# A change to a kernel

A Trainium2 kernel in raw Bass. Each change is traced through the code before it is run; then its result is given, and at the end why.

## The inputs

From the reference program:

~~~python
D_MODEL = 1024
BATCH = 1
SEQ = 512
DEPTH = 2
HEAD_DIM = 64
ROPE_DIMS = HEAD_DIM // 4
ROPE_THETA = 500000.0
Q_BLOCK = 128
CONV_W = 3
CONV_WIDTH = 512
DIFF_HEADS = 4
DIFF_V_DIM = 2 * HEAD_DIM
NSA_HEADS = 8
NSA_GROUPS = 2
NSA_HPG = NSA_HEADS // NSA_GROUPS
CMP_BLOCK = 32
CMP_STRIDE = 16
SEL_BLOCK = 64
SEL_TOPK = 16
N_LOCAL_SEL = 2
WINDOW = 512
PHI_HIDDEN = 128
BRANCH_WIDTH = 512
N_BRANCHES = 3
D_FF = 2816
ALPHA = (2 * DEPTH) ** 0.25
BETA = (8 * DEPTH) ** -0.25
LN_EPS = 1e-5
NEG = -1e30
BIG = 1e30
COL_SIZES = (CONV_WIDTH, CONV_WIDTH, CONV_WIDTH,
             DIFF_HEADS * 2 * HEAD_DIM, DIFF_HEADS * 2 * HEAD_DIM, DIFF_HEADS * DIFF_V_DIM,
             NSA_HEADS * HEAD_DIM, 6 * NSA_GROUPS * HEAD_DIM, N_BRANCHES * NSA_HEADS,
             N_BRANCHES * D_MODEL)
D_IN = sum(COL_SIZES)
SPLIT_POINTS = tuple(int(c) for c in np.cumsum(COL_SIZES)[:-1])
N_MIXERS = 2
N_A_LAYERS = (DEPTH + 1) // 2
N_B_LAYERS = DEPTH // 2
RMS_EPS = 1e-6
def setup_inputs(seed=0):
    out = dict(first_inputs(seed))
    for name, value in second_inputs(seed + 1).items():
        if name != "x":
            out[name + "_2"] = value
    return out
def setup_inputs(seed=0):
    import zlib
    import numpy as np
    out = dict(_drawn_inputs(seed))
    spreads = {}
    factors = {'diff_lambda': 2.957,
     'diff_subln': 6.569,
     'ffn_conv_b': 3.234,
     'a_gate_b_2': 8.0,
     'b_w1_2': 8.0,
     'b_w2_2': 8.0,
     'b_a0_2': 3.055,
     'b_a1_2': 3.023,
     'b_a2_2': 3.154,
     'b_gn_b_2': 8.0,
     'nsa_cmp_pos': 4.416,
     'a_conv_b_2': 3.256,
     'a_b_out_2': 3.48}
    for name, (base, spread) in spreads.items():
        noise = np.random.default_rng([zlib.crc32(name.encode()), seed]).standard_normal(out[name].shape)
        drawn = base * np.exp(spread * noise) if base else spread * noise
        out[name] = __import__('jax').numpy.asarray(drawn.astype(out[name].dtype))
    for name, factor in factors.items():
        out[name] = (out[name] * factor).astype(out[name].dtype)
    return out
~~~

## The kernel

This version passes the check below. Parts that the changes do not touch are left out, as marked.

~~~python
import concourse.bass as bass
from concourse import mybir
from concourse.alu_op_type import AluOpType as ALU
from contextlib import ExitStack
import math
import numpy as np
F32 = mybir.dt.float32
F32R = mybir.dt.float32r
ACT = mybir.ActivationFunctionType
AXX = mybir.AxisListType.X
P = 128
S = 512
D = 1024
KT = D // P
ST = S // P
DEPTH = 2
# ... lines 17 to 24 left out
FT = DFF // P
ALPHA = (2 * DEPTH) ** 0.25
# ... lines 27 to 29 left out
RING = 4
CHUNK = 8 * P
C_Z, C_DV, C_VSG, C_PHI, C_MERGE, C_WO, C_UP, C_DOWN = 28, 4, 4, 4, 36, 8, 2 * FT, 24
B_Z = 0
B_VSG = B_Z + C_Z
B_DV = B_VSG + C_VSG
B_PHI = B_DV + C_DV // 2
B_DV2 = B_PHI + C_PHI
B_MERGE = B_DV2 + C_DV // 2
B_WO = B_MERGE + C_MERGE
B_UP = B_WO + C_WO
B_DOWN = B_UP + C_UP
CPL = B_DOWN + C_DOWN
# ... lines 43 to 62 left out
MH, MT = 4, 2
# ... lines 64 to 76 left out
B_LRU = DEPTH * CPL
# ... lines 78 to 87 left out
SPL = CPL - C_PHI
def n_split(c):
    if c < CPL:
        return c if c <= B_PHI else c - C_PHI
    return DEPTH * SPL + sum(min(max(c - b, 0), n) for b, n in SPLIT_RUNS)
# ... lines 93 to 119 left out
def build(nc, a, out, stop=None):
    ctx = ExitStack()
    with ctx:
        def sb(name, shape, dt=F32):
            return ctx.enter_context(nc.sbuf_tensor(name, shape, dt))
        def sem(name):
            return ctx.enter_context(nc.semaphore(name))
        ps = ctx.enter_context(nc.psum_tensor("ps", [P, 8, 512], F32))
# ... lines 128 to 134 left out
        def over(name, first, n, dt=F32):
# ... lines 136 to 138 left out
        X, XL = over("X", 0, KT), over("X_lo", 0, KT, F32R)
        AH = over("source_hi", 8, KT, F32R)
        XH, XHF = AH, AH.bitcast(F32)
# ... lines 142 to 148 left out
        def tiles(*parts):
# ... lines 150 to 154 left out
        YH = tiles(over("Y_hi_a", 28, 4, F32R), over("Y_hi", 16, 8, F32R))
        YLs = tiles(over("Y_lo_a", 44, 4, F32R), over("Y_lo_b", 24, 4, F32R), over("Y_lo_c", 36, 4, F32R))
        RS = sb("RS", [P, S])
# ... lines 158 to 161 left out
        T1 = over("T1", 60, KT)
# ... lines 163 to 183 left out
        AM = sb("AM", [P, 2, 4, 4])
# ... lines 185 to 187 left out
        def cst(name):
            c, n = CCOL[name]
            return CST[:, c:c + n]
# ... lines 191 to 194 left out
        used = sem("used")
# ... lines 196 to 229 left out
        w_hi, w_lo = sem("w_hi"), sem("w_lo")
        sg = sem("sg")
        kv_swap = sem("kv_swap")
        mg = sem("mg")
        x1pre = sem("x1pre")
        x2pre = sem("x2pre")
        x1 = sem("x1")
        up_a = sem("up_a")
# ... lines 238 to 244 stand in the diff
        YC_ADD = LE[:].rearrange("p a b c t -> p (a b c t)")[:, 0:HPG * HD]
        MN = MEMT.rearrange("p t n -> p (t n)").rearrange("p (k s) -> p k s", k=KT)
        CST2 = CST2T.rearrange("p t n -> p (t n)")
        MK = Z[:, 8:12, :].rearrange("p k s -> p (k s)").rearrange("p (k s) -> p k s", k=KT)
        MV = Z[:, 12:16, :].rearrange("p k s -> p (k s)").rearrange("p (k n) -> p k n", k=2)
# ... lines 250 to 260 left out
        for L in range(2):
            wide = Z[:, 24:28, :].rearrange("p k s -> p (k s)") if L == 0 else LT.rearrange("p k s -> p (k s)")
            single = [Y[:, 8, :], Y[:, 9, :], YCF[:, 0, :], YCF[:, 1, :], VSGF[:, 0:S], CST[:, cos0:cos0 + S]] if L == 0 else \
                     [YCF[:, 2, :], YCF[:, 3, :], VSGF[:, S:2 * S], Y[:, 11, :], CST[:, cos0 + S:cos0 + 2 * S], RS[:]]
# ... lines 265 to 290 left out
        rms_sq, rms_var, rms_std, rms_y = [sem(f"rms_{k}") for k in ("sq", "var", "std", "y")]
# ... lines 292 to 312 left out
        kk = {k: sem(f"kk_{k}") for k in ("sq", "sum", "root", "cast", "done")}
        cum = sem("cum")
        mid_e = sem("mid_e")
        ch = [{k: sem(f"ch{L}_{k}") for k in ("exp", "hat", "tr", "tok", "g1", "g2", "g2m", "x0t", "x0", "z", "zm", "x", "xc",
                                              "p", "pc", "u", "uc", "s", "yc", "sc")} for L in range(2)]
        gn = {k: sem(f"gn_{k}") for k in ("center", "sq", "yc", "var", "rk", "bonus", "bout", "root", "cast", "out")}
        block = ctx.enter_context(nc.Block())
        @block.sync
        def _(sp):
            for j in range(RING):
                sp.dma_start(ring[:, j, :], a["weights"][j]).then_inc(landed[j], 16)
                if j < 2:
                    half = slice(j * KT // 2, (j + 1) * KT // 2)
                    sp.dma_start(X[:, half, :], a["x"][:, half, :]).then_inc(x_in[j], 16)
            sp.dma_start(CST[:], a["cst"]).then_inc(cst_in, 16)
# ... lines 328 to 333 left out
            for n in range(0, KT, 2):
                sp.wait_ge(xr2, 6 * KT + n + 2)
                sp.dma_start(out[:, n:n + 2, :], X[:, n:n + 2, :]).then_inc(out_done, 16)
            sp.wait_ge(out_done, KT // 2 * 16)
        @block.tensor
        def _(pe):
# ... lines 340 to 354 left out
            def first_quad(split, bank, hi, lo, ready, base, step=1, banks_free=None):
                for k in range(KT):
                    pe.wait_ge(ready, base + step * (k + 1))
                    for j in range(2):
                        if k == 0:
                            pe.wait_ge(w_lo, split + (j + 1))
                            if banks_free is not None:
                                pe.wait_ge(banks_free[0], banks_free[1] + (j + 1))
                        ins = three(ps[:, bank + j, :], wh(j, k), wl(j, k), tile(hi, k), tile(lo, k), k == 0, k == KT - 1)
                        if k == KT - 1:
                            ins.then_inc(used, 1)
                for j in range(2, RING):
                    if banks_free is not None:
                        pe.wait_ge(banks_free[0], banks_free[1] + (j + 1))
                    product(split + j, j, bank + j, hi, lo)
            def product(split, j, bank, hi, lo):
                pe.wait_ge(w_lo, split + 1)
                for k in range(KT):
                    ins = three(ps[:, bank, :], wh(j, k), wl(j, k), tile(hi, k), tile(lo, k), k == 0, k == KT - 1)
                ins.then_inc(used, 1)
            def tokens(split, j, part, n):
                pe.wait_ge(w_lo, split + 1)
                for t in range(ST):
                    for e in range(2):
                        k, c = 2 * part + e, slice(t * P, t * P + P)
# ... lines 380 to 393 stand in the diff
                if u > 0:
                    pe.wait_ge(at_exp, l * NU + u)
                for m in range(4):
                    if kind == "diff":
# ... lines 398 to 449 left out
            with pe.Fori(0, DEPTH) as l:
                Q = l * (CPL // RING)
                W0 = l * SPL
# ... lines 453 to 545 left out
                for c in range(4):
                    for t in range(ST):
                        ins = nc.tensor.transpose(ps[:, 4 + c, t * P:t * P + P],
                                                  YC[:, t, 2 * c:2 * c + 2, :].rearrange("p h d -> p (h d)"), cst("ident"))
                    ins.then_inc(ytr, 1)
                def branch(b, p, c):
                    pe.wait_ge(w_lo, W0 + (n_split(B_BR) + c + 1))
# ... lines 553 to 558 left out
                    ins.then_inc(used, 1)
                pe.wait_ge(y_lo, l * 12 + 8)
                for b in range(3):
                    if b == 2:
                        pe.wait_ge(y_lo, l * 12 + 12)
# ... lines 564 to 591 stand in the diff
            def rms(i, bank_cols=S):
                for n in range(KT):
                    pe.wait_ge(rms_sq, i * KT + n + 1)
                    src = T[:, n, 0:bank_cols]
                    ins = mm(ps[:, 5, 0:bank_cols], cst("mean"), src, start=(n == 0), stop=(n == KT - 1))
                ins.then_inc(rms_var, 1)
            def gemm(first, tiles, hi, lo, free, base, src, bank=0):
                first_quad(n_split(first), bank, hi, lo, src_lo, src, 1, (free, base))
                if tiles > RING:
                    with pe.Fori(1, tiles // RING) as i:
                        for j in range(RING):
                            pe.wait_ge(free, i * RING + (base + j + 1))
                            product(i * RING + (n_split(first) + j), j, bank + j, hi, lo)
            def tail(l):
# ... lines 606 to 609 left out
                with pe.Fori(0, C_MK // RING) as i:
                    for j in range(RING):
                        pe.wait_ge(mq, i * RING + (l * 16 + 8 + j + 1))
                        pe.wait_ge(w_lo, i * RING + (n_split(B + C_MQ) + j + 1))
# ... lines 614 to 616 left out
                for c in range(C_MV):
                    half, j = c // 4, c % 4
                    pe.wait_ge(w_lo, n_split(B + C_MQ + C_MK + c) + 1)
# ... lines 620 to 769 left out
            with pe.Fori(0, RC) as c:
                for half in range(2):
# ... lines 772 to 817 left out
                    for L in range(2):
                        s, B, o, it = chain(c, half, L)
                        pe.wait_ge(s["xc"], it * (2 * LEVELS + 1) + 2 * LEVELS + 1)
# ... lines 821 to 852 left out
            for n in range(KT):
# ... lines 854 to 860 left out
                if n >= 1:
                    pe.wait_ge(gn["sq"], n)
                    head_sums(4, n - 1, Z[:, 26 + (n - 1) % 2, :]).then_inc(gn["var"], 1)
            pe.wait_ge(gn["sq"], KT)
            head_sums(4, KT - 1, Z[:, 26 + (KT - 1) % 2, :]).then_inc(gn["var"], 1)
# ... lines 866 to 878 left out
        def _(act):
            av = nc.scalar.activation
            def round_chunk(quad, j):
                act.wait_ge(landed[j], quad * 16 + 16)
                av(RH[:, j, :], ring[:, j, :], ACT.Copy).then_inc(w_hi, 1)
            def ahead(quad, j, end=None):
                if end is None or quad * RING + j + 3 < end:
                    round_chunk(quad + (j + 3) // RING, (j + 3) % RING)
            def round_run(quad, before):
# ... lines 888 to 900 stand in the diff
            act.sem_inc(zc, 4)
            act.sem_inc(mg, 4)
            act.sem_inc(x1pre, 4)
            act.sem_inc(x2pre, 4)
# ... lines 905 to 910 left out
            for j in range(RING - 1):
                round_chunk(0, j)
                if j < 2:
                    act.wait_ge(x_in[j], 16)
                    for n in range(j * KT // 2, (j + 1) * KT // 2):
                        av(XH[:, n, :], X[:, n, :], ACT.Copy).then_inc(x0_hi, 1)
            act.wait_ge(cst_in, 16)
            with act.Fori(0, DEPTH) as l:
                C, Q = l * CPL, l * (CPL // RING)
                act.wait_ge(x_ready, l * 16 + 16)
                act.dma_start(PAR[:], a["par"][bass.ds(l, 1)].rearrange("a p c -> (a p) c")).then_inc(par_in, 16)
                with act.Fori(0, C_Z // RING) as i:
                    for j in range(RING):
                        act.wait_ge(used, C + i * RING + (j + 1))
                        ahead(Q + i, j)
                        av(Z[:, bass.ds(i * RING + j, 1), :], ps[:, j:j + 1, :], ACT.Copy).then_inc(zc, 1)
                def passed(c):
                    act.wait_ge(used, C + c + 1)
# ... lines 929 to 932 left out
                for t in range(ST):
                    av(VSG[:, t, :], ps[:, t, 0:VSG_N], ACT.Copy).then_inc(tokc, 1)
# ... lines 935 to 945 left out
                for t in range(ST):
                    av(DV[:, t, :], ps[:, t, :], ACT.Copy).then_inc(tokc, 1)
                act.wait_ge(lam_step, l * 2 + 1)
                av(LAM[:, 2 * HD + 2:2 * HD + 4], LAM[:, 2 * HD:2 * HD + 2], ACT.Exp).then_inc(lam_step, 1)
                def turned(u):
                    W = (UNITS[u][1] + 1) * P
                    for i in range(2):
# ... lines 953 to 956 left out
                        av(PT[:, t % 4, 0:W], ps[:, 4 + t % 2, 0:W], ACT.Copy).then_inc(at_pta, 1)
# ... lines 958 to 966 left out
                def gate(g):
                    act.wait_ge(used, C + B_MERGE + g + 1)
# ... lines 969 to 973 left out
                for u in range(NU):
                    if U_CS <= u < U_SEL:
# ... lines 976 to 979 left out
                        av(SCR[0:NCMP, 2 * (qi % 2):2 * (qi % 2) + 2, :], ps[0:NCMP, 4:6, :], ACT.Copy).then_inc(cs_pt, 1)
# ... lines 981 to 984 left out
                    if u == U_SEL + 3:
                        act.wait_ge(at_out, l * NU + U_SEL)
                        av(SCR[:, 0:4, :], YB.rearrange("p t h d -> p t (h d)"), ACT.Square).then_inc(yb_step, 1)
                        for c in range(4):
                            av(YH[c], Y[:, c, :], ACT.Copy).then_inc(y_hi, 1)
                    if u == U_SEL + 5:
                        act.wait_ge(yb_step, l * 4 + 2)
                        av(MS[:, 1, :], MS[:, 0, :], ACT.Sqrt, bias=cst("eps"), scale=1.0 / P).then_inc(yb_step, 1)
                for c in range(8):
                    act.wait_ge(ytr, l * 8 + c + 1)
                    kw = {"scale": LAM[:, 2 * HD + 6:2 * HD + 7]} if c < 4 else {}
                    av(YH[4 + c], ps[:, c, :], ACT.Copy, **kw).then_inc(y_hi, 1)
                for c in range(12):
                    act.wait_ge(used, C + B_BR + c + 1)
                    ahead(Q + (B_BR + c) // RING, c % RING)
                for n in range(KT):
                    act.wait_ge(mg, l * 24 + 4 + 16 + n + 1)
                    av(MR[n], M[n], ACT.Copy).then_inc(m_hi, 1)
# ... lines 1003 to 1008 stand in the diff
                        act.wait_ge(up_h, l * FT + i * 2 + (e + 1))
                        for v in range(2):
                            j = 2 * e + v
                            act.wait_ge(used, C + B_UP + i * RING + (j + 1))
                            ahead(Q + B_UP // RING + i, j)
                            f = i * 2 + (e + v * FT)
                            av(T1[:, j, :], ps[:, j, :], ACT.Identity, bias=PAR[:, bass.ds(f + PCOL["up_b"][0], 1)],
# ... lines 1016 to 1025 stand in the diff
                    if ready is not None:
                        act.wait_ge(ready, base + n + 1)
                    av(T[:, n, 0:cols], src[:, n, :], ACT.Square).then_inc(rms_sq, 1)
                act.wait_ge(rms_var, i + 1)
                if i == 1:
                    act.wait_ge(rms_y, NORMED[0])
                av(RS[:, 0:cols], ps[:, 5, 0:cols], ACT.Sqrt, bias=par2("rms_eps")).then_inc(rms_std, 1)
            def rms_out(i):
                act.wait_ge(rms_var, i + 1)
                av(RS[:], ps[:, 5, :], ACT.Sqrt, bias=par2("rms_eps")).then_inc(rms_std, 1)
            def copies(first, tiles, dst, at, done, func=ACT.Copy, cols=S, bias=None, bank=0, split=True, end=None):
                def quad(i):
                    for j in range(RING):
                        act.wait_ge(used, i * RING + (first + j + 1))
                        if split:
                            ahead(i + first // RING, j, end)
                        kw = {} if bias is None else {"bias": PAR2[:, bass.ds(i * RING + (bias + j), 1)]}
                        av(dst[:, bass.ds(i * RING + (at + j), 1), :], ps[:, bank + j:bank + j + 1, 0:cols], func, **kw).then_inc(done, 1)
                with act.Fori(0, tiles // RING - (end is not None)) as i:
# ... lines 1045 to 1047 left out
            def rounded(hi, src, ready, base):
                for n in range(KT):
                    act.wait_ge(ready, base + n + 1)
                    av(hi[:, n, :], src[:, n, :], ACT.Copy).then_inc(src_hi, 1)
            def tail(l):
                B = B_TAIL0 if l == 0 else B_TAIL1
                act.wait_ge(rms_y, NORMED[1])
                av(MNH, MN, ACT.Copy).then_inc(mem_hi, 1)
# ... lines 1056 to 1059 left out
                for c in range(C_MV):
                    act.wait_ge(used, B + C_MQ + C_MK + c + 1)
                    ahead((B + C_MQ + C_MK + c) // RING, c % RING)
                    if c % RING == RING - 1:
                        half = c // RING
                        for t in range(2):
                            av(MV[:, t, half * 512:half * 512 + 512], ps[:, 4 + 2 * half + t, :], ACT.Copy).then_inc(mv, 1)
                def exps(qi):
# ... lines 1068 to 1070 left out
                    for h in range(MH):
                        ins = av(MP[:, qi % 2, h, :], ps[:, 2 * (qi % 2) + h // 2, (h % 2) * S2:(h % 2) * S2 + S2], ACT.Exp,
                                 bias=AM[:, qi % 2, 1, h:h + 1], scale=(MT * P) ** -0.5, accum_out=AM[:, qi % 2, 2, h:h + 1])
                    ins.then_inc(m_exp, 1)
                exps(0)
                for qi in range(ST):
                    if qi + 1 < ST:
                        exps(qi + 1)
                    for kb in range(2):
                        act.wait_ge(m_tr, l * 2 * ST + 2 * qi + kb + 1)
                        av(Z[:, 16 + kb:24:2, qi * P:qi * P + P],
                           ps[:, 4 + 2 * (qi % 2) + kb, :].rearrange("p (h q) -> p h q", h=MH), ACT.Copy).then_inc(m_pt, 1)
                for c in range(KT):
                    act.wait_ge(m_o, l * KT + c + 1)
                    av(AH[:, c, :], ps[:, c % 4, :], ACT.Copy).then_inc(src_hi, 1)
# ... lines 1086 to 1117 left out
            def lru_gates(*chunks):
                for c in chunks:
                    act.wait_ge(used, B_LRU + C_LRU_IN + c + 1)
                    for b in range(4):
                        n = (c % 2) * 4 + b
                        av((Y if c < 2 else T)[:, n, :], ps[:, 4 * (c % 2) + b, :], ACT.Sigmoid,
                           bias=par2("gate_b", (c // 2) * KT + n, 1)).then_inc(lru_gate, 1)
# ... lines 1125 to 1165 left out
            for n in range(KT):
                if n == 4:
                    act.wait_ge(kk["sum"], KT)
                    av(ROWS, ps[0:NHR, 4, :], ACT.Sqrt).then_inc(kk["root"], 1)
                act.wait_ge(used, B_R + n + 1)
                av(Z[:, n, :], ps[:, (B_R + n) % 4, :], ACT.Copy).then_inc(rkv, 1)
            act.wait_ge(cum, KT)
            av(MID[:, 1:3], MID[:, 1:3], ACT.Exp, scale=-K0).then_inc(mid_e, 1)
            act.wait_ge(kk["done"], KT)
            with act.Fori(0, RC) as c:
                for half in range(2):
                    def lane(L):
                        return ch[L], LANES[L], 4 * L, 2 * (2 * half + L), c * 2 + half
                    for L in range(2):
# ... lines 1180 to 1185 left out
                        av(B["x"][:, 0:2, :], Z[:, 16 + n0:18 + n0, bass.ds(c * P, P)], ACT.Copy).then_inc(s["exp"], 1)
                    for L in range(2):
# ... lines 1188 to 1190 left out
                        av(B["vtok"].rearrange("p n c -> p (n c)"), ps[:, o + 1, 0:2 * P], ACT.Copy).then_inc(s["tok"], 1)
                    for L in range(2):
                        s, B, o, n0, it = lane(L)
                        act.wait_ge(s["x0"], it + 1)
                        av(B["x"].rearrange("p q t -> p (q t)"), ps[:, o + 2, :], ACT.Copy).then_inc(s["xc"], 1)
                    for v in range(LEVELS):
                        for L in range(2):
                            s, B, o, n0, it = lane(L)
                            for e, t in enumerate(("x", "xt")):
                                act.wait_ge(s["x"], it * (2 * LEVELS) + 2 * v + e + 1)
                                av(B[t].rearrange("p q t -> p (q t)"), ps[:, o + 1 + e, :], ACT.Copy).then_inc(s["xc"], 1)
# ... lines 1202 to 1207 left out
                    for L in range(2):
                        s, B, o, n0, it = lane(L)
                        act.wait_ge(s["u"], it + 1)
                        av(B["pu"][:, 1].rearrange("p q i -> p (q i)"), ps[:, o + 2, 0:4 * HD], ACT.Copy).then_inc(s["uc"], 1)
                    for L in range(2):
                        s, B, o, n0, it = lane(L)
                        act.wait_ge(s["s"], it + 2)
                        av(T[:, n0:n0 + 2, bass.ds(c * P, P)], ps[:, o + 3, 0:2 * P].rearrange("p (n t) -> p n t", n=2),
                           ACT.Copy).then_inc(s["yc"], 1)
            round_run((B_RWKV + C_RKV + C_LORA + C_G2) // RING, B_RWKV + C_RKV + C_LORA + C_G2 - 1)
            for n in range(KT):
                act.wait_ge(gn["center"], n + 1)
                if n >= 2:
                    act.wait_ge(gn["var"], n - 1)
                av(Z[:, 26 + n % 2, :], ps[:, n % 2, :], ACT.Square).then_inc(gn["sq"], 1)
                av(T[:, n, :], ps[:, n % 2, :], ACT.Copy).then_inc(gn["yc"], 1)
            act.wait_ge(gn["var"], KT)
            av(ROWS, ps[0:NHR, 4, :], ACT.Sqrt, bias=par2("gn_eps")[0:NHR], scale=1.0 / HD).then_inc(gn["root"], 1)
# ... lines 1226 to 1229 left out
        @block.vector
        def _(dve):
            v = nc.vector
            tt, ts, stt = v.tensor_tensor, v.tensor_scalar, v.scalar_tensor_tensor
            def remainder(lo, whole, hi, done, each=1):
# ... lines 1235 to 1259 stand in the diff
                v.tensor_reduce(AM[:, u % 2, 0, :], ps[:, 0:4, 0:W], AXX, ALU.max)
                dve.drain()
                ts(AM[:, u % 2, 1, :], AM[:, u % 2, 0, :], -SCALE, None, ALU.mult).then_inc(at_max, 1)
            def factors(l, u):
                kind, qi, which = UNITS[u]
# ... lines 1265 to 1268 left out
                if kind == "diff":
                    ts(AM[:, u % 2, 3, 1:4:2], AM[:, u % 2, 3, 1:4:2], LAM[:, 2 * HD + 5:2 * HD + 6], None, ALU.mult)
                    dve.drain()
                    for i in range(2):
                        b = (u % 2) * 4 + 2 * i
                        ts(PROB[:, b + 1, 0:W], PROB[:, b + 1, 0:W], AM[:, u % 2, 3, 2 * i + 1:2 * i + 2], None, ALU.mult)
                    dve.drain()
                    for i in range(2):
                        b = (u % 2) * 4 + 2 * i
                        ins = stt(PROB[:, b, 0:W], PROB[:, b, 0:W], AM[:, u % 2, 3, 2 * i:2 * i + 1], PROB[:, b + 1, 0:W], ALU.mult, ALU.add)
# ... lines 1279 to 1289 left out
            def outputs(l, u):
# ... lines 1291 to 1295 left out
                else:
# ... lines 1297 to 1301 left out
                    tt(y, y, o, ALU.add).then_inc(at_out, 1)
# ... lines 1303 to 1307 left out
            v.tensor_copy(CONST_R[:, P:2 * P], cst("maskneg")).then_inc(const_r, 1)
            with dve.Fori(0, DEPTH) as l:
                C = l * CPL
# ... lines 1311 to 1314 left out
                v.tensor_reduce(LAM[:, 2 * HD:2 * HD + 2], LAM[:, 0:2 * HD].rearrange("p (a d) -> p a d", a=2), AXX, ALU.add).then_inc(lam_step, 1)
# ... lines 1316 to 1373 left out
                tt(csf, csf, CM[:, 0, :].unsqueeze(2).to_broadcast([P, ST * NH, NCMP]), ALU.subtract).then_inc(cs_step, 1)
# ... lines 1375 to 1386 left out
                def compressed_output(qi):
                    dve.wait_ge(cs_av, l * ST + qi + 1)
                    tt(YC[:, qi], ps[:, 6, :].rearrange("p (h d) -> p h d", h=NH),
                       CM[:, 3, qi * NH:qi * NH + NH].unsqueeze(2).to_broadcast([P, NH, HD]), ALU.mult).then_inc(cs_out, 1)
                compressed_sums()
                for u in range(NU):
# ... lines 1393 to 1399 left out
                    if u == U_SEL + 4:
                        dve.wait_ge(yb_step, l * 4 + 1)
                        v.tensor_reduce(MS[:, 0, :], SCR[:, 0:4, :].rearrange("p t (h d) -> p (t h) d", h=DH), AXX, ALU.add).then_inc(yb_step, 1)
# ... lines 1403 to 1405 left out
                    if u == U_SEL + 6:
# ... lines 1407 to 1410 left out
                        tt(ybf, ybf, MS[:, 1, :].unsqueeze(2).to_broadcast([P, ST * DH, P]), ALU.mult).then_inc(yb_step, 1)
                for c in range(8):
                    dve.wait_ge(y_hi, l * 12 + 4 + c + 1)
                    hi = YH[4 + c].bitcast(F32)
                    if c < 4:
                        stt(YLs[4 + c], ps[:, c, :], LAM[:, 2 * HD + 6:2 * HD + 7], hi, ALU.mult, ALU.subtract).then_inc(y_lo, 1)
                    else:
                        remainder(YLs[4 + c], ps[:, c, :], hi, y_lo)
                for b in range(3):
                    for n in range(KT):
                        g = GATES[b * KT + n]
                        dve.wait_ge(sg, l * NGATE + b * KT + n + 1)
                        dve.wait_ge(used, C + B_BR + b * 4 + n // 2 + 1)
                        ins = tt(g, g, ps[:, n % 4, :], ALU.mult)
                        if b > 0:
                            dve.drain()
                            ins = tt(M[n], M[n], g, ALU.add)
                        ins.then_inc(mg, 1)
# ... lines 1429 to 1441 stand in the diff
                        for b in range(2):
                            j = 2 * e + b
                            dve.wait_ge(up_a, l * C_UP + i * RING + (j + 1))
                            f = i * 2 + (e + b * FT)
                            for k in (1, 0):
                                y = T1[:, j, 2 - k:S]
                                ins = stt(y, ps[:, j, 0:S - 2 + k], PAR[:, bass.ds(f + (PCOL["up_w"][0] + k * 2 * FT), 1)], y, ALU.mult, ALU.add)
# ... lines 1449 to 1452 left out
                        dve.wait_ge(up_g, l * FT + i * 2 + (e + 1))
                        t = bass.ds(i * 2 + e, 1)
                        tt(FH[:, t, :], T1[:, 4 + e:5 + e, :], T1[:, 2 * e + 1:2 * e + 2, :], ALU.mult)
                        dve.drain()
# ... lines 1457 to 1469 stand in the diff
                v.reciprocal(RS[:, 0:cols], RS[:, 0:cols])
                dve.drain()
            def rms(i, src, dst, gain, cols=S):
                inverse_root(i, cols)
                for n in range(KT):
                    stt(dst[:, n, :], src[:, n, :], gain[:, n:n + 1], RS[:, 0:cols], ALU.mult, ALU.mult).then_inc(rms_y, 1)
            def square_sum(n):
                if n == 0:
                    tt(RS[:], N[:, n, :], N[:, n, :], ALU.mult)
                else:
# ... lines 1480 to 1482 left out
                    ins = tt(RS[:], RS[:], TMP[1], ALU.add)
# ... lines 1484 to 1489 left out
            def residual(i, gain):
                inverse_root(i)
                for n0 in range(0, KT, 2):
# ... lines 1493 to 1495 left out
                    for n in (n0, n0 + 1):
                        tt(X[:, n, :], X[:, n, :], T[:, n, :], ALU.add).then_inc(xr2, 1)
                dve.drain()
            def rms_split(i, gain, base):
                inverse_root(i)
                for t in range(KT + 2):
                    if t < KT:
                        stt(N[:, t, :], X[:, t, :], gain[:, t:t + 1], RS[:], ALU.mult, ALU.mult).then_inc(rms_y, 1)
                    if t >= 2:
                        remainders(NL, N, base, t - 2, t - 1)
            def remainders(lo, whole, base, first=0, end=KT):
                for n in range(first, end):
                    dve.wait_ge(src_hi, base + n + 1)
                    remainder(lo[:, n, :], whole[:, n, :], XHF[:, n, :], src_lo)
            def gain(l, i):
                return par2("ln", (l * 6 + i) * KT, KT)
            def tail(l):
# ... lines 1513 to 1515 left out
                def maxima2(qi):
# ... lines 1517 to 1520 left out
                    ts(AM[:, qi % 2, 1, :], AM[:, qi % 2, 0, :], -((MT * P) ** -0.5), None, ALU.mult).then_inc(m_max, 1)
                maxima2(0)
                for qi in range(ST):
# ... lines 1524 to 1529 left out
                    tt(p, p, AM[:, qi % 2, 3, :].unsqueeze(2).to_broadcast([P, MH, S2]), ALU.mult).then_inc(m_p, 1)
# ... lines 1531 to 1683 left out
            with dve.Fori(0, RC) as c:
                for half in range(2):
# ... lines 1686 to 1716 left out
                    for L in range(2):
# ... lines 1718 to 1724 left out
                        tt(st, st, MID[:, 2, n0:n0 + 2, bass.ds(c, 1)].to_broadcast([P, 2, HD]), ALU.mult).then_inc(s["sc"], 1)
                    dve.drain()
            def bonus_in(n):
                if n >= 2:
                    dve.wait_ge(gn["bonus"], n - 1)
                stt(Z[:, 24 + n % 2, :], Z[:, n, :], par2("r_k", n, 1), Z[:, 8 + n, :], ALU.mult, ALU.mult).then_inc(gn["rk"], 1)
# ... lines 1731 to 1739 left out
            for n in range(KT):
                dve.wait_ge(gn["yc"], n + 1)
                dve.wait_ge(gn["cast"], n + 1)
                stt(T[:, n, :], T[:, n, :], par2("gn_g", n, 1), ps[:, 5 + n % 2, :], ALU.mult, ALU.mult)
                dve.drain()
                stt(T[:, n, :], T[:, n, :], par2("gn_b", n, 1), Z[:, 16 + n, :], ALU.add, ALU.add)
                dve.drain()
                tt(Y[:, n, :], T[:, n, :], ps[:, [7, 0][n % 2], :], ALU.mult).then_inc(gn["out"], 1)
            remainders(YL, Y, SRC["rwo"])
# ... lines 1749 to 1752 left out
        def _(pool):
            def remainder(split, j):
                pool.wait_ge(w_hi, split + 1)
                nc.gpsimd.tensor_tensor(RL[:, j, :], ring[:, j, :], RH[:, j, :].bitcast(F32), ALU.subtract).then_inc(w_lo, 1)
            def remainders(split, quads):
# ... lines 1758 to 1771 stand in the diff
def _blocks(w, nk):
    t = _tiles(w)
    t = np.concatenate([t, np.zeros((t.shape[0], P, nk - t.shape[2], P), w.dtype)], axis=2) if nk > t.shape[2] else t
    return t.reshape(t.shape[0], P, nk * P)
def _rows(w):
# ... lines 1777 to 1901 left out
~~~

## The check

Each version is built for the chip and then run in the instruction-level simulator with its race detector on. The run must end, and the outputs must be finite and agree with the reference within bounds. A version can fail by a data race, a semaphore race, a deadlock, NaN or inf, wrong values, a read of memory that it has not written, or a refusal by the build. The simulator fills memory that was never written with NaN and refuses most reads of bytes that still belong to an earlier tile. The race detector takes semaphore waits and drains, with what follows from them, as order. Queue order serves between TensorE's matmuls and transposes, except in the row-tile case below; on another engine it does not order a compute instruction's write after an earlier compute instruction's read, whatever the distance. It also counts as data races, when nothing orders them, two engines on one PSUM bank and 32-partition quadrant, reads included; two matmuls from different row tiles of one tiling mode into one bank and quadrant; and two Pool instructions in which different Q7 cores both read or both write the same 16 partitions, the cores being counted from each operand's start partition. A wait on an engine's compute instruction covers its earlier compute instructions. Most reads of SBUF or PSUM bytes last written under another tensor's name are refused, padding included.

## Change 1, to the kernel above

~~~diff
--- before.py
+++ after.py
@@ -238,7 +238,14 @@
         up_c = sem("up_c")
         up_g = sem("up_g")
         up_h = sem("up_h")
-        ln = {k: sem(f"ln_{k}") for k in ("mean", "xc", "sq", "var", "std", "y", "hi")}
+        ln = {k: sem(f"ln_{k}") for k in ("dve", "xc", "sums", "act", "pool", "y", "hi")}
+        LN_FIRST, LN_SUM, LN_VAR = 1, 2, 3
+        LN_SHIFT, LN_MEAN, LN_SQMEAN = 1, 2, 3
+        LN_ACT, LN_MSQ, LN_MCOPY, LN_STD = KT + 3, KT + 1, KT + 2, KT + 3
+        LN_POOL, LN_QADD = KT - 2 + RING, KT - 2
+        SQ = [T1[:, 4, :], T1[:, 5, :]]
+        QSUM, SHIFT, MEAN = T1[:, 6, :], T1[:, 7, :], T1[:, 7, :]
+        JUNK = sb("JUNK", [P, 1])
         PAR2 = sb("PAR2", [P, NPAR2])
         LRU = sb("LRU", [P, 4, KT])
         MID = sb("MID", [P, 3, KT, RC])
@@ -380,14 +387,19 @@
                         ins = three(ps[:, t, 0:n], XH[:, k, c], XL[:, k, c], RH[:, j, e * 512:e * 512 + n],
                                     RL[:, j, e * 512:e * 512 + n], k == 0, k == KT - 1)
                 ins.then_inc(used, 1)
-            def layer_norm(l, i, pre, pre_base):
+            def shift(l, i):
+                pe.wait_ge(ln["dve"], (l * 2 + i) * 3 + LN_FIRST)
+                mm(ps[:, 4, :], cst("mean"), X[:, 0, :], start=True, stop=True).then_inc(ln["sums"], 1)
+            def layer_norm(l, i):
                 s, at = ln, l * 2 + i
-                pe.wait_ge(pre, l * KT + pre_base + KT)
-                mm(ps[:, 4, :], cst("mean"), RS[:], start=True, stop=True).then_inc(s["mean"], 1)
-                for n in range(KT):
-                    pe.wait_ge(s["sq"], at * KT + n + 1)
-                    ins = mm(ps[:, 5, :], cst("mean"), T1[:, n, :], start=(n == 0), stop=(n == KT - 1))
-                ins.then_inc(s["var"], 1)
+                pe.wait_ge(s["dve"], at * 3 + LN_SUM)
+                mm(ps[:, 4, :], cst("mean"), RS[:], start=True, stop=False)
+                pe.wait_ge(s["pool"], at * LN_POOL + LN_QADD)
+                mm(ps[:, 5, :], cst("mean"), QSUM, start=True, stop=False)
+                pe.wait_ge(s["xc"], at * KT + KT)
+                mm(ps[:, 4, :], cst("mean"), X[:, KT - 1, :], start=False, stop=True).then_inc(s["sums"], 1)
+                pe.wait_ge(s["act"], at * LN_ACT + KT)
+                mm(ps[:, 5, :], cst("mean"), SQ[(KT - 1) % 2], start=False, stop=True).then_inc(s["sums"], 1)
             def scores(l, u):
                 kind, qi, which = UNITS[u]
                 W = (qi + 1) * P
@@ -564,28 +576,31 @@
                     for p in range(4):
                         branch(b, p, 4 * b + p)
                 first_quad(W0 + n_split(B_WO), 0, MR, ML, m_lo, l * KT)
+                shift(l, 0)
                 for j in range(RING):
-                    pe.wait_ge(x1pre, l * KT + RING + (j + 1))
+                    pe.wait_ge(x1pre, l * RING + RING + (j + 1))
                     product(W0 + (n_split(B_WO) + RING + j), j, j, MR, ML)
-                layer_norm(l, 0, x1pre, 4)
+                layer_norm(l, 0)
                 first_quad(W0 + n_split(B_UP), 0, XH, XL, x1, l * KT, 1, (up_c, l * C_UP))
                 with pe.Fori(1, C_UP // RING) as i:
                     for j in range(RING):
                         pe.wait_ge(up_c, l * C_UP + i * RING + (j + 1))
                         product(W0 + i * RING + (n_split(B_UP) + j), j, j, XH, XL)
-                with pe.Fori(0, 2) as i:
+                for i in range(2):
+                    if i == 1:
+                        shift(l, 1)
                     for n in range(4):
                         pe.wait_ge(up_c, l * C_UP + C_UP + n + 1)
-                        pe.wait_ge(x2pre, l * KT + i * 4 + (n + 1))
+                        pe.wait_ge(x2pre, l * RING + (i * RING + n + 1))
                         for c in range(3):
                             f = 3 * n + c
                             pe.wait_ge(up_h, l * FT + min(8 * c + 8, FT) + 2)
-                            pe.wait_ge(w_lo, W0 + i * 12 + (n_split(B_DOWN) + f + 1))
+                            pe.wait_ge(w_lo, W0 + (i * 12 + n_split(B_DOWN) + f + 1))
                             for k in range(8 * c, min(8 * c + 8, FT)):
                                 ins = three(ps[:, n, :], wh(f % RING, k - 8 * c), wl(f % RING, k - 8 * c), FHR[:, k, :], FL[:, k, :],
                                             k == 0, k == FT - 1)
                             ins.then_inc(used, 1)
-                layer_norm(l, 1, x2pre, 4)
+                layer_norm(l, 1)
             def rms_out(i):
                 pe.wait_ge(rms_sq, i * KT + KT)
                 mm(ps[:, 5, :], cst("mean"), RS[:], start=True, stop=True).then_inc(rms_var, 1)
@@ -888,13 +903,20 @@
                 act.wait_ge(used, before)
                 for j in range(RING - 1):
                     round_chunk(quad, j)
+            def squared(l, i, n):
+                at = l * 2 + i
+                act.wait_ge(ln["xc"], at * KT + n + 1)
+                if n >= 2:
+                    act.wait_ge(ln["pool"], at * LN_POOL + max(1, n - 2))
+                av(SQ[n % 2], X[:, n, :], ACT.Square).then_inc(ln["act"], 1)
             def layer_norm(l, i, bias):
                 s, at = ln, l * 2 + i
-                for n in range(KT):
-                    act.wait_ge(s["xc"], at * KT + n + 1)
-                    av(T1[:, n, :], X[:, n, :], ACT.Square).then_inc(s["sq"], 1)
-                act.wait_ge(s["var"], at + 1)
-                av(RS[:], ps[:, 5, :], ACT.Sqrt, bias=cst("eps")).then_inc(s["std"], 1)
+                av(JUNK[:], cst("eps"), ACT.Sqrt)
+                act.wait_ge(s["sums"], at * 3 + LN_MEAN)
+                av(SQ[KT % 2], ps[:, 4, :], ACT.Square).then_inc(s["act"], 1)
+                av(MEAN, ps[:, 4, :], ACT.Copy).then_inc(s["act"], 1)
+                act.wait_ge(s["dve"], at * 3 + LN_VAR)
+                av(RS[:], QSUM, ACT.Sqrt, bias=cst("eps")).then_inc(s["act"], 1)
                 for n in range(KT):
                     act.wait_ge(s["y"], at * KT + n + 1)
                     av(XH[:, n, :], X[:, n, :], ACT.Identity, bias=par(bias, n, 1)).then_inc(s["hi"], 1)
@@ -1003,6 +1025,8 @@
                 for c in range(C_WO):
                     act.wait_ge(used, C + B_WO + c + 1)
                     ahead(Q + (B_WO + c) // RING, c % RING)
+                    for n in range(RING) if c == RING - 1 else (c,) if c >= RING else ():
+                        squared(l, 0, n)
                 layer_norm(l, 0, "ln1_b")
                 with act.Fori(0, C_UP // RING) as i:
                     for e in range(2):
@@ -1016,10 +1040,12 @@
                                scale=PAR[:, bass.ds(f + (PCOL["up_w"][0] + 2 * 2 * FT), 1)]).then_inc(up_a, 1)
                         act.wait_ge(up_c, l * C_UP + i * RING + (2 * e + 5))
                         av(T1[:, 4 + e, :], T1[:, 2 * e, :], ACT.Gelu).then_inc(up_g, 1)
-                with act.Fori(0, C_DOWN // RING) as i:
-                    for j in range(RING):
-                        act.wait_ge(used, C + B_DOWN + i * RING + (j + 1))
-                        ahead(Q + B_DOWN // RING + i, j)
+                for c in range(C_DOWN):
+                    act.wait_ge(used, C + (B_DOWN + c + 1))
+                    ahead(Q + (B_DOWN + c) // RING, c % RING)
+                    if c % 3 == 2 and c // 3 >= RING - 1:
+                        for n in range(RING) if c // 3 == RING - 1 else (c // 3,):
+                            squared(l, 1, n)
                 layer_norm(l, 1, "ln2_b")
             def rms(i, src, ready, base, cols=S):
                 for n in range(KT):
@@ -1235,25 +1261,58 @@
                 tt(lo, whole, hi, ALU.subtract).then_inc(done, each)
             def layer_norm(l, i, gain, bias, done, each):
                 s, at = ln, l * 2 + i
-                dve.wait_ge(s["mean"], at + 1)
-                for n in range(KT):
-                    tt(X[:, n, :], X[:, n, :], ps[:, 4, :], ALU.subtract).then_inc(s["xc"], 1)
-                dve.wait_ge(s["std"], at + 1)
+                def less(*tiles):
+                    for n in tiles:
+                        tt(X[:, n, :], X[:, n, :], ps[:, 4, :], ALU.subtract)
+                dve.wait_ge(s["sums"], at * 3 + LN_MEAN)
+                less(0, 1)
+                dve.wait_ge(s["act"], at * LN_ACT + LN_MSQ)
+                dve.wait_ge(s["sums"], at * 3 + LN_SQMEAN)
+                tt(QSUM, ps[:, 5, :], SQ[KT % 2], ALU.subtract).then_inc(s["dve"], 1)
+                less(2, 3)
+                dve.wait_ge(s["act"], at * LN_ACT + LN_STD)
                 v.reciprocal(RS[:], RS[:])
                 dve.drain()
                 for t in range(KT + 2):
+                    if RING <= t < KT:
+                        dve.wait_ge(s["pool"], at * LN_POOL + (LN_QADD + t - RING + 1))
                     if t < KT:
                         stt(X[:, t, :], X[:, t, :], par(gain, t, 1), RS[:], ALU.mult, ALU.mult).then_inc(s["y"], 1)
                     if t >= 2:
                         n = t - 2
                         dve.wait_ge(s["hi"], at * KT + n + 1)
                         stt(XL[:, n, :], X[:, n, :], par(bias, n, 1), XHF[:, n, :], ALU.add, ALU.subtract).then_inc(done, each)
-            def whole_residual(x, xl, xh, out, done):
-                stt(x, xl.bitcast(F32), ALPHA, out, ALU.mult, ALU.add)
-                dve.drain()
-                stt(x, xh, ALPHA, x, ALU.mult, ALU.add)
-                dve.drain()
-                tt(RS[:].unsqueeze(1), RS[:].unsqueeze(1), x, ALU.add).then_inc(done, 1)
+            def whole_residual(l, i, ready, each, done):
+                s, at = ln, l * 2 + i
+                xl = XL.bitcast(F32)
+                for n in range(RING):
+                    dve.wait_ge(used, ready + each * (n + 1))
+                    stt(X[:, n, :], xl[:, n, :], ALPHA, ps[:, n, :], ALU.mult, ALU.add).then_inc(done, 1)
+                    dve.drain()
+                    ins = stt(X[:, n, :], XHF[:, n, :], ALPHA, X[:, n, :], ALU.mult, ALU.add)
+                    if n == 0:
+                        ins.then_inc(s["dve"], 1)
+                dve.wait_ge(s["sums"], at * 3 + LN_SHIFT)
+                ts(SHIFT, ps[:, 4, :], float(KT), None, ALU.mult)
+                dve.drain()
+                for n in range(RING):
+                    tt(X[:, n, :], X[:, n, :], SHIFT, ALU.subtract).then_inc(s["xc"], 1)
+                dve.drain()
+                tt(RS[:], X[:, 0, :], X[:, 1, :], ALU.add)
+                for n in range(RING, KT):
+                    stt(X[:, n, :], xl[:, n, :], ALPHA, SHIFT, ALU.mult, ALU.subtract)
+                    dve.drain()
+                    stt(X[:, n, :], XHF[:, n, :], ALPHA, X[:, n, :], ALU.mult, ALU.add)
+                    if n == RING:
+                        tt(RS[:], RS[:], X[:, 2, :], ALU.add)
+                        dve.drain()
+                    ins = tt(RS[:], RS[:], X[:, n - 1, :], ALU.add)
+                    if n == KT - 1:
+                        ins.then_inc(s["dve"], 1)
+                    dve.wait_ge(used, ready + each * (n + 1))
+                    dve.drain()
+                    tt(X[:, n, :], X[:, n, :], ps[:, n - RING, :], ALU.add).then_inc(s["xc"], 1)
+                    dve.drain()
             def maxima(l, u):
                 W = (UNITS[u][1] + 1) * P
                 dve.wait_ge(at_sc, l * NU + u + 1)
@@ -1429,13 +1488,7 @@
                 for n in range(KT):
                     dve.wait_ge(m_hi, l * KT + n + 1)
                     remainder(ML[n], M[n], MR[n].bitcast(F32), m_lo)
-                v.memset(RS[:], 0.0)
-                with dve.Fori(0, 2) as i:
-                    for j in range(RING):
-                        dve.wait_ge(used, C + B_WO + i * RING + (j + 1))
-                        t = bass.ds(i * RING + j, 1)
-                        whole_residual(X[:, t, :], XL[:, t, :], XHF[:, t, :], ps[:, j:j + 1, :], x1pre)
-                dve.drain()
+                whole_residual(l, 0, C + B_WO, 1, x1pre)
                 layer_norm(l, 0, "ln1_g", "ln1_b", x1, 1)
                 with dve.Fori(0, C_UP // RING) as i:
                     for e in range(2):
@@ -1457,13 +1510,7 @@
                         v.tensor_copy(FHR[:, t, :], FH[:, t, :])
                         dve.drain()
                         remainder(FL[:, t, :], FH[:, t, :], FHRF[:, t, :], up_h)
-                v.memset(RS[:], 0.0)
-                with dve.Fori(0, 2) as i:
-                    for n in range(4):
-                        dve.wait_ge(used, C + B_DOWN + i * 12 + 3 * (n + 1))
-                        t = bass.ds(i * 4 + n, 1)
-                        whole_residual(X[:, t, :], XL[:, t, :], XHF[:, t, :], ps[:, n:n + 1, :], x2pre)
-                dve.drain()
+                whole_residual(l, 1, C + B_DOWN, 3, x2pre)
                 layer_norm(l, 1, "ln2_g", "ln2_b", x_ready, 2)
             def inverse_root(i, cols=S):
                 dve.wait_ge(rms_std, i + 1)
@@ -1758,14 +1805,41 @@
                 with pool.Fori(0, quads) as i:
                     for j in range(RING):
                         remainder(split + i * RING + j, j)
+            def layer_norm(l, i, first, each):
+                s, at = ln, l * 2 + i
+                for n in range(KT):
+                    for c in range(each * n, each * n + each):
+                        remainder(l * SPL + (n_split(first) + 3 + c), (c + 3) % RING)
+                    for t in (1, 2, 3) if n == 3 else (n,) if 3 < n < KT - 1 else ():
+                        pool.wait_ge(s["act"], at * LN_ACT + t + 1)
+                        nc.gpsimd.tensor_tensor(QSUM, SQ[0] if t == 1 else QSUM, SQ[t % 2], ALU.add).then_inc(s["pool"], 1)
+                        pool.drain()
+                pool.wait_ge(s["act"], at * LN_ACT + LN_MCOPY)
+                for n in range(RING, KT):
+                    nc.gpsimd.tensor_tensor(X[:, n, :], X[:, n, :], MEAN, ALU.subtract).then_inc(s["pool"], 1)
+            def several(split, chunks):
+                for n, c in enumerate(chunks):
+                    remainder(split + n, c % RING)
+            several(0, range(RING - 1))
             with pool.Fori(0, DEPTH) as l:
                 W0 = l * SPL
-                remainders(W0, B_DV // RING)
+                several(W0 + (RING - 1), (RING - 1,))
+                remainders(W0 + RING, B_DV // RING - 1)
                 for c in (B_DV, B_DV + 1, B_DV2, B_DV2 + 1):
                     remainder(W0 + n_split(c), c % RING)
-                remainders(W0 + n_split(B_MERGE), (CPL - B_MERGE) // RING)
+                remainders(W0 + n_split(B_MERGE), (B_WO - B_MERGE) // RING)
+                several(W0 + n_split(B_WO), range(RING - 1))
+                layer_norm(l, 0, B_WO, 1)
+                several(W0 + n_split(B_UP + RING - 1), (RING - 1,))
+                remainders(W0 + n_split(B_UP + RING), C_UP // RING - 1)
+                several(W0 + n_split(B_DOWN), range(RING - 1))
+                layer_norm(l, 1, B_DOWN, 3)
             for first, n in SPLIT_RUNS:
-                remainders(n_split(first), n // RING)
+                if first == B_LRU:
+                    several(n_split(first) + RING - 1, (RING - 1,))
+                    remainders(n_split(first) + RING, n // RING - 1)
+                else:
+                    remainders(n_split(first), n // RING)
 def _tiles(w):
     k, n = w.shape
     return w.reshape(k // P, P, n // P, P).transpose(2, 1, 0, 3)
~~~

### Trace

1. Hunks, in order.
- Semaphores: `ln` gets keys `dve, xc, sums, act, pool, y, hi`. SQ takes T1 tiles 4 and 5, QSUM tile 6, SHIFT and MEAN both tile 7. JUNK is new, [P,1].
- PE: `shift` writes bank 4. `layer_norm` writes banks 4 and 5 and increments `sums`. The `x1pre`/`x2pre` waits now step by RING, and the down loop is unrolled.
- ACT: `squared` fills SQ. `layer_norm` reads bank 4 twice, then QSUM. The WO and DOWN chunk loops call `squared`.
- DVE: `whole_residual` is rewritten with the shift, and `layer_norm` subtracts the mean from tiles 0 to 3.
- Pool: adds squares into QSUM, subtracts MEAN from tiles 4 to 7, and reorders its split remainders by three chunks.

2. Counts per layer norm (KT=8, RING=4).
- `dve`: n=0, the n=7 RS add, and the variance give 3, against the stride 3.
- `sums`: shift 1, bank-4 stop 2, bank-5 stop 3, against the stride 3.
- `act`: 8 squares, MSQ 9, MCOPY 10, STD 11, equal to LN_ACT = 11.
- `pool`: t=1,2,3 at n=3, then t=4,5,6, give 6 adds; 4 subtractions make 10 = LN_POOL.
- `xc`: 4 + 4 = 8.
All strides agree.

3. `x1pre` starts at 4 by `act.sem_inc(x1pre, 4)` and now gains 4 per layer. PE waits for `l*RING + RING + (j+1)`, which is 5..8 at l=0 and 9..12 at l=1. These are met when DVE has read banks 0..3. For `x2pre`, i=0 at l=0 needs 1..4 (met at the start), i=1 needs 5..8, and l=1, i=0 also needs 5..8, the total after layer 0. No shortfall.

4. Can the Pool reorder deadlock? It first does chunks 0..2 and begins the loop at chunk 3. In WO, c=0..7 covers chunks 3..10, that is WO 3..7 and UP 0..2; afterwards `B_UP + RING - 1` takes UP 3. In DOWN, c=0..23 covers 3..26, the last three being the next layer's 0..2, or the B_LRU chunks, whose run then starts at 3. At n=3 of WO, Pool splits chunk 6 and then waits for squares 1..3. ACT at c=3 has called `ahead` for chunk 6 first and then squares 0..3. Square 2 needs `pool` 1, which needs square 1 only. PE's shift follows first_quad, which needs chunks 0..3 alone. There is no cycle.

5. Is SQ overwritten early? Square 2 (SQ[0]) waits pool 1, the add that read squares 0 and 1. Square 3 waits 1, square 4 waits 2, square 5 waits 3, square 6 waits 4 and square 7 waits 5: each is the add that read the slot. MSQ overwrites SQ[0], which held square 6. It follows `sums` MEAN, and PE reached that only after `pe.wait_ge(s["pool"], at * LN_POOL + LN_QADD)`, so add t=6 is finished. Closed by that wait.

6. Arithmetic. RS gathers X0+X1, at n=4 X2 and X3, then X4, X5, X6 at n=5, 6, 7; X7 is added by the second matmul into bank 4. QSUM holds squares 0..6 and square 7 comes by matmul into bank 5. SHIFT is the mean of tile 0, a constant along the features, which the mean subtraction removes. Tiles 0..3 lose SHIFT explicitly, and tiles 4..7 in their first stt. Values hold.

7. SHIFT and MEAN share tile 7. The last SHIFT reader is the stt at n=7, ahead of the RS add that increments LN_SUM. PE waits for that before its bank-4 matmul, and ACT writes MEAN after that matmul. Ordered. X tiles: DVE's `less` follows MEAN and so follows squares 0..3. Pool writes X7 after MCOPY, which ACT issued after square 7, and the PE read of X7 ended before MEAN. The stt for tiles 4..7 waits for the Pool count 6+1..6+4.

8. Bank 4 after the mean. The DVE lines are:
`dve.wait_ge(s["sums"], at * 3 + LN_MEAN)` then `less(0, 1)`, where each call reads `ps[:, 4, :]`.
The ACT lines are:
`act.wait_ge(s["sums"], at * 3 + LN_MEAN)` then `av(SQ[KT % 2], ps[:, 4, :], ACT.Square)` and `av(MEAN, ps[:, 4, :], ACT.Copy)`.
With at=0 both engines wait for `sums` 2 and start from the same PE increment. Is there anything that orders `less(0, 1)` against MSQ? DVE's wait for LN_MSQ stands after `less(0, 1)`, so it cannot put ACT's read first. In the other direction, ACT would need a wait on a DVE instruction after `less(0, 1)`; its next one, for LN_VAR, stands after both of its bank-4 reads. Neither way is there an edge.

9. Does a read against a read matter? The Trainium skill's PSUM page states that ScalarE and VectorE reads of one bank and quadrant at once raise PSUM_COLLISION, reads included, and the check counts the pair as a data race. Both operands span all 128 partitions of bank 4, so all four quadrants coincide. The same fault appears a second time: `less(2, 3)` runs after a wait for LN_MSQ only, so it is unordered with the MCOPY read of bank 4.

10. Could an earlier fault come first? The old form had DVE alone reading bank 4 and ACT alone reading bank 5. In the new code before the mean, bank 4 is written by shift and read by DVE's `ts(SHIFT, ...)`, ordered by LN_SHIFT. PE's next write waits for LN_SUM, after that read. Banks 0..3 are read by DVE only after `used`, and PE rewrites them after `x1pre`. In bank 5 DVE waits for LN_SQMEAN. DVE's accumulations into RS have a drain between dependent steps.

11. New operands. Pool touches SBUF only. `tt(QSUM, ps[:, 5, :], SQ[...])` has one PSUM input. JUNK is written and never read, and its source is the loaded constant. Nothing there refuses the build.

12. Forecast. Counts, progress and values hold, but the first layer norm leaves ScalarE and VectorE reading bank 4 from one common wait with no order between them. That holds on every schedule, so a PSUM bank data race should be reported at layer 0.

Verdict before the run: it fails with a data race (chance of passing: 4 in 100).

### Result

The version failed with a data race.

~~~text
PsumBankConflict: PSUM bank conflict (core 0): Activation READ(ps) and the earlier DVE READ(ps) both use PSUM bank 4, partitions 0-31, and nothing orders them: the earlier instruction is DVE instruction #417 and engine Activation is only synchronized with DVE instructions through #415.
Prior Instruction I-15006 : DVE TensorTensor out=[dt.float32@X_51_set+512:[[4096, 128], [1, 512]]] in=[dt.float32@X_51_set+512:[[4096, 128], [1, 512]], dt.float32@ps_set+2048:[[4096, 128], [1, 512]]] op=AluOpType.subtract 
Current Instruction I-11284 : ACT Activation wait:S[ln_sums]>=R[Activation_tmp_11281] out=[dt.float32@T1_76_set+2048:[[4096, 128], [1, 512]]] in=[dt.float32@ps_set+2048:[[4096, 128], [1, 512]], 0, 1, 0] func=ActivationFunctionType.Square  update:S[ln_act]++1
~~~

## Trying a fix

Step 8 already found this fault: Activation READ(ps), the Square `av(SQ[KT % 2], ps[:, 4, :], ACT.Square)`, meets DVE #417, a subtract of `less(0, 1)`, on bank 4, while Activation is synchronized only through DVE #415. Waiting for LN_MCOPY before `less(0, 1)` also covers step 9's `less(2, 3)`.

~~~diff
--- before.py
+++ after.py
@@ -1266,6 +1266,6 @@
                         tt(X[:, n, :], X[:, n, :], ps[:, 4, :], ALU.subtract)
                 dve.wait_ge(s["sums"], at * 3 + LN_MEAN)
+                dve.wait_ge(s["act"], at * LN_ACT + LN_MCOPY)
                 less(0, 1)
-                dve.wait_ge(s["act"], at * LN_ACT + LN_MSQ)
                 dve.wait_ge(s["sums"], at * 3 + LN_SQMEAN)
                 tt(QSUM, ps[:, 5, :], SQ[KT % 2], ALU.subtract).then_inc(s["dve"], 1)
~~~

Both ScalarE reads of bank 4 now end before any `less`, and the count for LN_MCOPY also covers the earlier Square that the QSUM subtraction reads. ACT issues both reads after LN_MEAN alone, without waiting for a later DVE instruction, so no cycle appears, and no count changes. The next writer of bank 4, `shift`, waits for a later DVE increment. The remaining risk is a second fault past this point, in a left-out line or in the values. Chance of passing: 80 in 100.

The patched version passed the check.

The pass confirms the wait: both ScalarE reads of bank 4 end before any `less`. It cures the fault in the simulator's check; the patched version was not run on a chip. The QSUM subtraction now also waits for MCOPY, whose result it does not use; that overlap is given up. "The next writer of bank 4, `shift`" holds after norm 0 only: after norm 1 of layer 0 the `ps[:, 4 + c, ...]` transposes precede it. What orders the writers of bank 4 after norm 1 stands in left-out lines, so only the pass speaks for that order.

## Why change 1 failed

The deciding rule, in the Trainium skill's PSUM page and in the check, is that two engines on one bank and quadrant conflict, reads included. Before the change DVE's subtract read bank 4 too, but ACT's layer norm read only `ps[:, 5, :]`. The page measured PSUM_COLLISION and wrong read data for ScalarE-read with VectorE-read, so a chip run could be harmed if the reads overlap (not run).

The trace in hindsight. Step 8 decided it, with the named lines and the missing edges.

Two steps have false words that leave their conclusions standing. Step 4: "which needs square 1 only"; the add waits for `act` t + 1 = 2, so squares 0 and 1, and follows the split of chunk 6. Step 9: "after a wait for LN_MSQ only"; `sums` `LN_SQMEAN` (3) is waited for as well, though neither covers MCOPY, `act` 10. Step 10 is incomplete: "PE rewrites them after `x1pre`" covers only the reads of the first four WO tiles. Norm 1 uses `x2pre`, and after norm 0's reads at n=4..7 the `first_quad` of UP waits for `x1`.

The second pair in step 9, `less(2, 3)` against MCOPY, is sound from the code but not in the message. The patched version orders it by the same wait, now for LN_MCOPY and ahead of `less(0, 1)`. Since that wait is all that the patch alters, its pass supports the verdicts on counts, deadlock and arithmetic.

To carry over. When a change gives a second engine an access to a PSUM bank and quadrant that another engine uses, look for waits that order the two accesses, even if both are reads. Two engines released by the same increment get no order from it, and accesses by two engines to one bank and quadrant conflict when nothing orders them.
